# A change to a kernel

A Trainium2 kernel in Tile. Each change is traced through the code before it is run; then its result is given, and at the end why.

## The inputs

From the reference program:

~~~python
D_MODEL = 1024
BATCH = 1
SEQ = 512
DEPTH = 2
HEAD_DIM = 64
ROPE_THETA = 10000.0
NORM_EPS = 1e-6
PLE_DIM = 256
BLOCK = 128
A_HEADS = 8
IDX_HEADS = 8
IDX_DIM = 64
TOPK_MAX = 256
B_HEADS = 8
B_KV_HEADS = 2
B_WINDOW = 128
C_HEADS = 8
C_PATTERNS = ((128, 1), (512, 4), (2048, 16))
D_HEADS = 4
D_QK_DIM = 64
D_V_DIM = 128
A_WIDTH = A_HEADS * HEAD_DIM
B_WIDTH = B_HEADS * HEAD_DIM
C_WIDTH = C_HEADS * HEAD_DIM
D_WIDTH = D_HEADS * D_V_DIM
EVEN_SPLITS = (A_WIDTH, HEAD_DIM, HEAD_DIM, IDX_HEADS * IDX_DIM, IDX_DIM, IDX_HEADS, A_WIDTH,
               B_WIDTH, B_KV_HEADS * HEAD_DIM, B_KV_HEADS * HEAD_DIM, B_WIDTH)
ODD_SPLITS = (C_WIDTH, C_WIDTH, C_WIDTH, C_WIDTH,
              D_HEADS * 2 * D_QK_DIM, D_HEADS * 2 * D_QK_DIM, D_WIDTH, D_WIDTH)
kernel_name = 'hybrid_dsa_swa_dilated_diff_trunk'
~~~

The reference program's inputs, by name, type and shape:

~~~text
x: float32 [1, 512, 1024]
p: float32 [2, 1, 512, 256]
norm_gain: float32 [2, 1024]
w_in_even: float32 [1, 1024, 3016]
w_out_even: float32 [1, 1024, 1024]
a_q_gain: float32 [1, 64]
a_k_gain: float32 [1, 64]
idx_k_gain: float32 [1, 64]
b_q_gain: float32 [1, 64]
b_k_gain: float32 [1, 64]
b_sinks: float32 [1, 8]
w_in_odd: float32 [1, 1024, 4096]
w_out_odd: float32 [1, 1024, 1024]
c_q_gain: float32 [1, 64]
c_k_gain: float32 [1, 64]
d_q_gain: float32 [1, 64]
d_k_gain: float32 [1, 64]
d_lambda_q1: float32 [1, 64]
d_lambda_k1: float32 [1, 64]
d_lambda_q2: float32 [1, 64]
d_lambda_k2: float32 [1, 64]
d_subln_gain: float32 [1, 128]
ple_norm_gain: float32 [2, 1024]
w_ple_gate: float32 [2, 1024, 1024]
w_ple_proj: float32 [2, 256, 1024]
~~~

## The kernel

This version passes the check below.

~~~python
import math
from contextlib import ExitStack
import numpy as np
import concourse.bass as bass
import concourse.tile as tile
from concourse import mybir
from concourse._compat import with_exitstack
F32 = mybir.dt.float32
F32R = mybir.dt.float32r
AF = mybir.ActivationFunctionType
ALU = mybir.AluOpType
AX = mybir.AxisListType
P = 128
T = 512
NT = T // P
D = 1024
NK = D // P
HD = 64
EPS = 1e-6
BIG = 1.0e30
GONE = -3.0e38
BOOST = 0
NA = True
VECS = ("a_q_gain", "a_k_gain", "idx_k_gain", "b_q_gain", "b_k_gain", "c_q_gain", "c_k_gain", "d_q_gain", "d_k_gain",
        "d_lambda_q1", "d_lambda_k1", "d_lambda_q2", "d_lambda_k2")
CPACK = 1792
TOPK = 128
IDX_SCALE = 512.0 ** -0.5
LAMBDA_INIT = 0.8 - 0.6 * math.exp(-0.3)
EVEN = dict(aq=0, ak=512, av=576, iq=640, ik=1152, iw=1216, ag=1224, bq=1736, bk=2248, bv=2376, bg=2504)
ODD = dict(cq=0, ck=512, cv=1024, cg=1536, dq=2048, dk=2560, dv=3072, dg=3584)
@with_exitstack
def tile_trunk(ctx: ExitStack, tc: tile.TileContext, a: dict, out: bass.AP):
    nc = tc.nc
    PSUM = bass.MemoryType.PSUM
    const = ctx.enter_context(tc.tile_pool(name="const", bufs=1))
    sb = ctx.enter_context(tc.tile_pool(name="sb", bufs=2))
    ps = ctx.enter_context(tc.tile_pool(name="ps", bufs=1, space=PSUM))
    cnt = [0]
    def uid(s):
        cnt[0] += 1
        return f"{s}{cnt[0]}"
    def s_bank():
        return ps.tile([P, 512], F32, name=uid("sk"), tag="sk", bufs=2)
    def t_bank():
        return ps.tile([P, 512], F32, name=uid("tk"), tag="tk", bufs=1)
    def mm_bank():
        return ps.tile([P, 512], F32, name=uid("mm"), tag="mm", bufs=4)
    def o_bank():
        return ps.tile([P, 512], F32, name=uid("ob"), tag="ob", bufs=1)
    def slot(shape, dt=F32):
        return sb.tile(shape, dt, name=uid("slot"), tag="slot", bufs=5)
    def tmp(shape=(P, 512), tag="t", bufs=4, dt=F32):
        return sb.tile(list(shape), dt, name=uid(tag), tag=tag, bufs=bufs)
    def tiny(n, tag="tiny", bufs=8):
        return sb.tile([P, n], F32, name=uid(tag), tag=f"{tag}{n}", bufs=bufs)
    X = const.tile([P, NT, D], F32, name="X")
    def load_x(t):
        nc.sync.dma_start(out=X[:, t, :], in_=a["x"][0, t * P:(t + 1) * P, :])
    def gain_tile(src):
        g = sb.tile([P, D], F32, name=uid("gain"), tag="gain", bufs=1)
        nc.sync.dma_start(out=g, in_=src.partition_broadcast(P))
        return g
    cpack = const.tile([P, CPACK], F32, name="cpack")
    ident = const.tile([P, P], F32, name="ident")
    cs = cpack[:, 0:256].rearrange("p (t d) -> p t d", t=NT)
    sn = cpack[:, 256:512].rearrange("p (t d) -> p t d", t=NT)
    mcausal = cpack[:, 512:1024]
    mwin = cpack[:, 1024:1280]
    mdil = cpack[:, 1280:1792]
    vpack = const.tile([P, len(VECS) * HD + 8], F32, name="vpack")
    mhalf = const.tile([P, 8], F32, name="mhalf")
    nc.vector.memset(mhalf, -0.5)
    def vec(name):
        i = VECS.index(name)
        return vpack[:, i * HD:(i + 1) * HD]
    sinkp = vpack[:, len(VECS) * HD:]
    AT = const.tile([P, 2, NK, T], F32R, name="AT")
    Y = const.tile([P, NK, T], F32, name="Y")
    def hilo(hi, lo, src):
        nc.scalar.copy(out=hi, in_=src)
        nc.vector.tensor_tensor(out=lo, in0=src, in1=hi.bitcast(F32), op=ALU.subtract)
    def load_w(parts, kts):
        raws = []
        n = sum(w for _, w in parts)
        for kt in kts:
            raw = sb.tile([P, 512], F32, name=uid("raw"), tag="raw", bufs=4)
            o = 0
            for src, w in parts:
                nc.sync.dma_start(out=raw[:, o:o + w], in_=src[kt * P:(kt + 1) * P, :])
                o += w
            raws.append((kt, raw[:, :n]))
        return raws, n
    def split_w(raws_n):
        raws, n = raws_n
        pieces = []
        for kt, raw in raws:
            w2 = sb.tile([P, 2, 512], F32R, name=uid("w2"), tag="w2", bufs=8)
            hilo(w2[:, 0, :n], w2[:, 1, :n], raw)
            pieces.append((kt, w2))
        return pieces, n
    def weights(parts, kts):
        out_ = []
        for kt in kts:
            with tc.high_priority(offset=BOOST):
                ps_, n = split_w(load_w(parts, [kt]))
            out_ += ps_
        return out_, n
    gated = {}
    PASSES = ((0, 0), (0, 1), (1, 0))
    def proj_tok(pieces_n, evac, tiles=range(NT), order="kt", act=None):
        pieces, n = pieces_n
        act = AT if act is None else act
        banks = {}
        last = len(pieces) - 1
        def mms(t, i):
            kt, w2 = pieces[i]
            for c, (xa, wa) in enumerate(PASSES):
                nc.tensor.matmul(banks[t][:, :n], act[:, xa, kt, t * P:(t + 1) * P], w2[:, wa, :n],
                                 start=(i == 0 and c == 0), stop=(i == last and c == 2))
        if order == "kt":
            for t in tiles:
                banks[t] = mm_bank()
            for i in range(last + 1):
                for t in tiles:
                    mms(t, i)
            for t in tiles:
                evac(t, banks[t])
        else:
            for t in tiles:
                banks[t] = mm_bank()
                for i in range(last + 1):
                    mms(t, i)
                evac(t, banks[t])
    def proj_gate(pieces_n, y0, done):
        pieces, n = pieces_n
        banks = [mm_bank() for _ in range(4)]
        last = len(pieces) - 1
        for i, (kt, w2) in enumerate(pieces):
            for m in range(4):
                for c, (xa, wa) in enumerate(PASSES):
                    nc.tensor.matmul(banks[m], w2[:, wa, m * P:(m + 1) * P], AT[:, xa, kt, :],
                                     start=(i == 0 and c == 0), stop=(i == last and c == 2))
        d = done * P
        for m in range(4):
            y = Y[:, y0 + m, :]
            th = tmp()
            nc.scalar.activation(out=th, in_=banks[m], func=AF.Tanh, scale=0.5)
            if done:
                nc.vector.scalar_tensor_tensor(out=th[:, :d], in0=th[:, :d], scalar=1.0, in1=banks[m][:, :d],
                                               op0=ALU.add, op1=ALU.mult)
            if done < NT:
                nc.vector.scalar_tensor_tensor(out=y[:, d:], in0=th[:, d:], scalar=1.0, in1=banks[m][:, d:],
                                               op0=ALU.add, op1=ALU.mult)
            if done:
                nc.vector.tensor_tensor(out=y[:, :d], in0=y[:, :d], in1=th[:, :d], op=ALU.mult)
        gated[y0] = True
    def rs_pow(ss, n, eps):
        e = tiny(n)
        nc.gpsimd.tensor_scalar(out=e, in0=ss, scalar1=1.0, scalar2=eps, op0=ALU.mult, op1=ALU.add)
        rs = tiny(n)
        nc.gpsimd.tensor_tensor(out=rs, in0=e, in1=mhalf[:, :n], op=ALU.pow)
        return rs
    def norm_tile(t, g):
        h = sb.tile([P, D], F32, name=uid("h"), tag="h", bufs=1)
        ss = tiny(1)
        nc.scalar.activation(out=h, in_=X[:, t, :], func=AF.Square, scale=1.0 / 32.0, accum_out=ss)
        rs = rs_pow(ss, 1, EPS)
        for half in range(2):
            c = slice(half * 512, half * 512 + 512)
            nc.vector.scalar_tensor_tensor(out=h[:, c], in0=X[:, t, c], scalar=rs[:, 0:1], in1=g[:, c],
                                           op0=ALU.mult, op1=ALU.mult)
            b = s_bank()
            for i in range(4):
                kt = half * 4 + i
                nc.tensor.transpose(b[:, i * P:(i + 1) * P], h[:, kt * P:(kt + 1) * P], ident)
            hs = slice(half * 4, half * 4 + 4)
            bv = b.rearrange("p (k n) -> p k n", k=4)
            hilo(AT[:, 0, hs, t * P:(t + 1) * P], AT[:, 1, hs, t * P:(t + 1) * P], bv)
    def rope_gain(name, qscale):
        tab = sb.tile([P, 2, NT, HD], F32, name=uid("tab"), tag="tab", bufs=3)
        rope_table(tab[:, 0], tab[:, 1], name, qscale)
        return tab
    def rope_table(tabc, tabs, name, qscale):
        g = vec(name)
        nc.vector.scalar_tensor_tensor(out=tabc, in0=cs, scalar=qscale,
                                       in1=g.unsqueeze(1).to_broadcast([P, NT, HD]), op0=ALU.mult, op1=ALU.mult)
        for half in range(2):
            lo, other = half * 32, 32 - half * 32
            nc.vector.scalar_tensor_tensor(out=tabs[:, :, lo:lo + 32], in0=sn[:, :, lo:lo + 32], scalar=qscale,
                                           in1=g[:, other:other + 32].unsqueeze(1).to_broadcast([P, NT, 32]),
                                           op0=ALU.mult, op1=ALU.mult)
    def rope(raw, nh, tabc, tabs, normed):
        if normed:
            sq = tmp()
            nc.scalar.activation(out=sq[:, :nh * HD], in_=raw, func=AF.Square)
            ss = tiny(nh)
            nc.vector.tensor_reduce(out=ss, in_=sq[:, :nh * HD].rearrange("p (h d) -> p h d", h=nh),
                                    axis=AX.X, op=ALU.add)
            rs = rs_pow(ss, nh, HD * EPS)
        else:
            rs = None
        t1 = tmp()
        t2 = tmp()
        nc.vector.tensor_tensor(out=t1[:, :nh * HD].rearrange("p (h d) -> p h d", h=nh),
                                in0=raw.rearrange("p (h d) -> p h d", h=nh), in1=tabc, op=ALU.mult)
        nc.vector.tensor_tensor(out=t2[:, :nh * HD].rearrange("p (h s d) -> p h s d", h=nh, s=2),
                                in0=raw.rearrange("p (h s d) -> p h s d", h=nh, s=2)[:, :, ::-1, :],
                                in1=tabs.rearrange("p h (s d) -> p h s d", s=2), op=ALU.mult)
        nc.vector.tensor_tensor(out=t1[:, :nh * HD], in0=t1[:, :nh * HD], in1=t2[:, :nh * HD], op=ALU.add)
        return t1, rs
    def head_evac(dst, tab, normed=True):
        def evac(t, bank):
            raw = tmp(tag="raww", bufs=2)
            nc.scalar.copy(out=raw, in_=bank)
            bc = [P, 8, HD]
            y, rs = rope(raw, 8, tab[0][:, t, :].unsqueeze(1).to_broadcast(bc),
                         tab[1][:, t, :].unsqueeze(1).to_broadcast(bc), normed)
            if normed:
                nc.vector.tensor_tensor(out=y.rearrange("p (h d) -> p h d", h=8),
                                        in0=y.rearrange("p (h d) -> p h d", h=8),
                                        in1=rs.unsqueeze(2).to_broadcast(bc), op=ALU.mult)
            b = t_bank()
            for i in range(4):
                nc.tensor.transpose(b[:, i * P:(i + 1) * P], y[:, i * P:(i + 1) * P], ident)
            nc.scalar.copy(out=dst[:, :, t * P:(t + 1) * P], in_=b.rearrange("p (k n) -> p k n", k=4))
        return evac
    def exp_rows(bank, o, n, mask, init, nm, den):
        pr = sb.tile([P, 512], F32, name=uid("pr"), tag="pr", bufs=6)
        nc.vector.tensor_tensor_reduce(out=pr[:, :n], in0=bank[:, o:o + n], in1=mask, scale=1.0,
                                       scalar=init, op0=ALU.add, op1=ALU.min, accum_out=nm)
        nc.scalar.activation(out=pr[:, :n], in_=pr[:, :n], func=AF.Exp, scale=-1.0, bias=nm,
                             accum_out=den)
        return pr
    def probs_t(prs, nkb):
        outs = []
        groups = [[0, 1]] if nkb * len(prs) <= 4 and len(prs) == 2 else [[j] for j in range(len(prs))]
        for grp in groups:
            b = t_bank()
            o = 0
            pt = sb.tile([P, 512], F32, name=uid("pt"), tag="pt", bufs=2)
            for j in grp:
                mine = []
                for kb in range(nkb):
                    nc.tensor.transpose(b[:, o:o + P], prs[j][:, kb * P:(kb + 1) * P], ident)
                    mine.append(pt[:, o:o + P])
                    o += P
                outs.append(mine)
            nc.scalar.copy(out=pt[:, :o], in_=b[:, :o])
        return outs
    def scores(qT, kT, p, qb, key0, n, hk):
        outs = []
        for j in range(2):
            bank = s_bank()
            off = 0
            rows = slice(64 * j, 64 * j + 64)
            nc.tensor.matmul(bank[:, off:off + n], qT[rows, p, qb * P:(qb + 1) * P],
                             kT(hk + j)[rows, key0 * P:key0 * P + n], start=True, stop=True)
            outs.append((bank, off))
        return outs
    def attend(qb, key0, qT, kT, V, mask, y0, sink=None, norm_act=False):
        nkb = qb + 1 - key0
        n = nkb * P
        ob = o_bank()
        for p in range(4):
            prs = []
            nm = tiny(2, tag="nm")
            den = tiny(2, tag="den")
            for j, (bank, off) in enumerate(scores(qT, kT, p, qb, key0, n, 2 * p)):
                h = 2 * p + j
                init = 3.0e38 if sink is None else sink[0][:, h:h + 1]
                prs.append(exp_rows(bank, off, n, mask[:, :n], init, nm[:, j:j + 1], den[:, j:j + 1]))
            if sink is not None:
                es = tiny(2, tag="es")
                nc.vector.tensor_tensor(out=es, in0=nm, in1=sink[1][:, 2 * p:2 * p + 2], op=ALU.add)
                nc.scalar.activation(out=es, in_=es, func=AF.Exp)
                nc.vector.tensor_tensor(out=den, in0=den, in1=es, op=ALU.add)
            r = tiny(2, tag="r")
            nc.vector.reciprocal(out=r, in_=den)
            for j in range(2):
                if norm_act:
                    nc.scalar.activation(out=prs[j][:, :n], in_=prs[j][:, :n], func=AF.Copy, scale=r[:, j:j + 1])
                else:
                    nc.vector.tensor_scalar(out=prs[j][:, :n], in0=prs[j][:, :n], scalar1=r[:, j:j + 1],
                                            scalar2=None, op0=ALU.mult)
            pts = probs_t(prs, nkb)
            for kb in range(nkb):
                for j in range(2):
                    nc.tensor.matmul(ob[64 * j:64 * j + 64, p * P:(p + 1) * P], V(2 * p + j, key0 + kb),
                                     pts[j][kb], start=(kb == 0), stop=(kb == nkb - 1))
        put_y(y0, qb, ob, 0.5)
    def put_y(y0, qb, bank, scale):
        ys = Y[:, y0:y0 + 4, qb * P:(qb + 1) * P]
        bv = bank.rearrange("p (k n) -> p k n", k=4)
        if gated.get(y0):
            nc.vector.scalar_tensor_tensor(out=ys, in0=bv, scalar=scale, in1=ys, op0=ALU.mult, op1=ALU.mult)
        else:
            nc.scalar.activation(out=ys, in_=bv, func=AF.Copy, scale=scale)
    def split_y(m):
        hilo(AT[:, 0, m, :], AT[:, 1, m, :], Y[:, m, :])
    def add_x(col):
        def evac(t, bank):
            nc.vector.tensor_tensor(out=X[:, t, col:col + 512], in0=X[:, t, col:col + 512], in1=bank, op=ALU.add)
        return evac
    def ple_pT(layer):
        pT = slot([P, 2, 2, T], F32R)
        for t in range(NT):
            pt_ = tmp()
            nc.sync.dma_start(out=pt_[:, :256], in_=a["p"][layer, 0, t * P:(t + 1) * P, :])
            b = t_bank()
            for i in range(2):
                nc.tensor.transpose(b[:, i * P:(i + 1) * P], pt_[:, i * P:(i + 1) * P], ident)
            bv = b[:, :256].rearrange("p (k n) -> p k n", k=2)
            hilo(pT[:, 0, :, t * P:(t + 1) * P], pT[:, 1, :, t * P:(t + 1) * P], bv)
        return pT
    def ple_half(layer, pT, c):
        pw = slot([P, NT, 512])
        wp = weights([(a["w_ple_proj"][layer][:, c * 512:(c + 1) * 512], 512)], range(2))
        def evac(t, bank):
            nc.scalar.copy(out=pw[:, t, :], in_=bank)
        proj_tok(wp, evac, act=pT)
        return pw
    def cols(w, o, n=512):
        return [(w[:, o:o + n], n)]
    def out_half(wout, y0, order):
        for c in range(2):
            w = weights(cols(wout, c * 512), range(y0, y0 + 4))
            if c == 0:
                for m in range(y0, y0 + 4):
                    split_y(m)
            proj_tok(w, add_x(c * 512), order="kt" if c == 0 else order)
    def ple(layer, pws, last):
        for c in range(2):
            w = weights(cols(a["w_ple_gate"][layer], c * 512), range(NK))
            def evac(t, bank, c=c):
                th = tmp()
                nc.scalar.activation(out=th, in_=bank, func=AF.Tanh, scale=0.5)
                nc.vector.scalar_tensor_tensor(out=th, in0=th, scalar=1.0, in1=pws[c][:, t, :],
                                               op0=ALU.add, op1=ALU.mult)
                xs = X[:, t, c * 512:(c + 1) * 512]
                nc.vector.scalar_tensor_tensor(out=xs, in0=th, scalar=0.5, in1=xs, op0=ALU.mult, op1=ALU.add)
                if last:
                    nc.sync.dma_start(out=out[0, t * P:(t + 1) * P, c * 512:(c + 1) * 512], in_=xs)
            proj_tok(w, evac, order="tok")
    def causal(qb):
        return mcausal[:, (3 - qb) * P:]
    we = a["w_in_even"][0]
    def ecols(k):
        return cols(we, EVEN[k])
    load_x(1)
    nc.sync.dma_start(out=ident, in_=a["c_ident"])
    gain = gain_tile(a["norm_gain"][0])
    wiq = load_w(ecols("iq"), range(4))
    load_x(2)
    norm_tile(1, gain)
    wiq, n = split_w(wiq)
    for kt in range(4, 8):
        wiq += split_w(load_w(ecols("iq"), [kt]))[0]
    wiq = (wiq, n)
    load_x(3)
    nc.sync.dma_start(out=cpack, in_=a["c_pack"])
    load_x(0)
    nc.sync.dma_start(out=vpack, in_=a["c_vecs"].partition_broadcast(P))
    wsm = []
    for i in range(2):
        wr = slot([P, 4, 512])
        nc.sync.dma_start(out=wr[:, :, :456], in_=a["w_small"][i * 512:(i + 1) * 512, :].rearrange("(k p) n -> p k n", p=P))
        wsm.append(wr)
    for t in (2, 3, 0):
        norm_tile(t, gain)
    iqT = slot([P, 4, T])
    proj_tok(wiq, head_evac(iqT, (cs, sn), normed=False), order="tok", tiles=(1, 2, 3))
    wsmall = split_w(([(kt, wsm[kt // 4][:, kt % 4, :456]) for kt in range(NK)], 456))
    ktab = Y[:, 0:4, :].rearrange("p a (b h d) -> p (a b) h d", b=2, h=4).rearrange("p (u t) h d -> p u t h d", u=2)
    for i, (gname, sc) in enumerate((("a_k_gain", 8.0), ("idx_k_gain", 8.0 * IDX_SCALE), ("b_k_gain", 8.0),
                                     ("b_k_gain", 8.0))):
        rope_table(ktab[:, 0, :, i, :], ktab[:, 1, :, i, :], gname, sc)
    kTe = slot([P, 4, T])
    Ve = const.tile([P, NT, 200], F32, name="Ve")
    def small_evac(t, bank):
        raw = tmp(tag="raww", bufs=2)
        nc.scalar.copy(out=raw[:, :256], in_=bank[:, :256])
        nc.scalar.copy(out=Ve[:, t, :], in_=bank[:, 256:456])
        y, rs = rope(raw[:, :256], 4, ktab[:, 0, t], ktab[:, 1, t], True)
        z = tmp()
        nc.vector.tensor_tensor(out=z.rearrange("p (h u d) -> p h u d", h=4, u=2),
                                in0=y[:, :256].rearrange("p (h d) -> p h d", h=4).unsqueeze(2).to_broadcast([P, 4, 2, HD]),
                                in1=rs.unsqueeze(2).unsqueeze(3).to_broadcast([P, 4, 2, HD]), op=ALU.mult)
        b = t_bank()
        for i in range(4):
            nc.tensor.transpose(b[:, i * P:(i + 1) * P], z[:, i * P:(i + 1) * P], ident)
        nc.scalar.copy(out=kTe[:, :, t * P:(t + 1) * P], in_=b.rearrange("p (k n) -> p k n", k=4))
    proj_tok(wsmall, small_evac, order="kt")
    def index(qb):
        n = (qb + 1) * P
        acc = sb.tile([P, n], F32, name=uid("acc"), tag=f"acc{qb}", bufs=1)
        for h in range(8):
            b = s_bank()
            rows = slice(64 * (h % 2), 64 * (h % 2) + 64)
            nc.tensor.matmul(b[:, :n], iqT[rows, h // 2, qb * P:(qb + 1) * P], kTe[rows, 1, :n],
                             start=True, stop=True)
            rel = tmp()
            nc.scalar.activation(out=rel[:, :n], in_=b[:, :n], func=AF.Relu)
            w = Ve[:, qb, 192 + h:193 + h]
            if h == 0:
                nc.vector.scalar_tensor_tensor(out=acc[:, :n], in0=rel[:, :n], scalar=w, in1=causal(qb),
                                               op0=ALU.mult, op1=ALU.subtract)
            else:
                nc.vector.scalar_tensor_tensor(out=acc[:, :n], in0=rel[:, :n], scalar=w, in1=acc[:, :n],
                                               op0=ALU.mult, op1=ALU.add)
        return acc
    def select(qb, acc):
        n = (qb + 1) * P
        for _ in range(TOPK // 8):
            m8 = tiny(8, tag="m8", bufs=2)
            nc.vector.max(out=m8, in_=acc[:, :n])
            nc.vector.match_replace(out=acc[:, :n], in_to_replace=m8, in_values=acc[:, :n], imm_value=GONE)
        nc.vector.tensor_scalar(out=acc[:, :n], in0=acc[:, :n], scalar1=0.5 * GONE, scalar2=BIG,
                                op0=ALU.is_gt, op1=ALU.mult)
        return acc
    tab_bq = rope_gain("b_q_gain", -1.0)
    tab_aq = rope_gain("a_q_gain", -1.0)
    sink = const.tile([P, 2, 8], F32, name="sink")
    nc.vector.tensor_copy(out=sink[:, 1, :], in_=sinkp)
    nc.vector.tensor_scalar(out=sink[:, 0, :], in0=sink[:, 1, :], scalar1=-1.0, scalar2=None, op0=ALU.mult)
    def attend_b(qb):
        k0 = max(0, qb - 1)
        attend(qb, k0, bqT, lambda h: kTe[:, 2 + h // 4, :], lambda h, kb: Ve[:, kb, 64 + 64 * (h // 4):128 + 64 * (h // 4)],
               mwin[:, 0:256] if qb else mwin[:, 128:256], 4, sink=(sink[:, 0, :], sink[:, 1, :]), norm_act=NA)
    def attend_a(qb, mask):
        attend(qb, 0, aqT, lambda h: kTe[:, 0, :], lambda h, kb: Ve[:, kb, 0:64], mask, 0, norm_act=NA)
    wbq = weights(ecols("bq"), range(NK))
    idx = {qb: index(qb) for qb in (1, 2, 3)}
    mA = {0: causal(0), 1: select(1, idx[1])}
    bqT = slot([P, 4, T])
    proj_tok(wbq, head_evac(bqT, (tab_bq[:, 0], tab_bq[:, 1])))
    waq = weights(ecols("aq"), range(NK))
    attend_b(0)
    attend_b(1)
    mA[2] = select(2, idx[2])
    aqT = slot([P, 4, T])
    proj_tok(waq, head_evac(aqT, (tab_aq[:, 0], tab_aq[:, 1])))
    wbg = weights(ecols("bg"), range(NK))
    attend_b(2)
    attend_b(3)
    attend_a(0, mA[0])
    attend_a(1, mA[1])
    mA[3] = select(3, idx[3])
    proj_gate(wbg, 4, 4)
    wag = weights(ecols("ag"), range(NK))
    attend_a(2, mA[2])
    proj_gate(wag, 0, 3)
    wo = a["w_out_even"][0]
    attend_a(3, mA[3])
    out_half(wo, 4, "kt")
    pT = ple_pT(0)
    pw0 = ple_half(0, pT, 0)
    pw1 = ple_half(0, pT, 1)
    pg = gain_tile(a["ple_norm_gain"][0])
    out_half(wo, 0, "tok")
    for t in range(NT):
        norm_tile(t, pg)
    gain = gain_tile(a["norm_gain"][1])
    ple(0, (pw0, pw1), False)
    for t in range(NT):
        norm_tile(t, gain)
    wd = a["w_in_odd"][0]
    def ocols(k):
        return cols(wd, ODD[k])
    tab_ck = rope_gain("c_k_gain", 8.0)
    tab_cq = rope_gain("c_q_gain", -1.0)
    tab_dk = rope_gain("d_k_gain", 8.0)
    tab_dq = rope_gain("d_q_gain", -1.0)
    lq = vpack[:, 9 * HD:13 * HD].rearrange("p (v d) -> p v d", v=4)
    lqv = lq.rearrange("p (u v) d -> p u v d", u=2)
    nc.vector.tensor_tensor(out=lqv[:, :, 0, :], in0=lqv[:, :, 0, :], in1=lqv[:, :, 1, :], op=ALU.mult)
    ld = const.tile([P, 2], F32, name="ld")
    nc.vector.tensor_reduce(out=ld, in_=lqv[:, :, 0, :], axis=AX.X, op=ALU.add)
    nc.scalar.activation(out=ld, in_=ld, func=AF.Exp)
    neglam = const.tile([P, 1], F32, name="neglam")
    nc.vector.tensor_tensor(out=neglam, in0=ld[:, 1:2], in1=ld[:, 0:1], op=ALU.subtract)
    nc.vector.tensor_scalar(out=neglam, in0=neglam, scalar1=-LAMBDA_INIT, scalar2=None, op0=ALU.add)
    subg = const.tile([P, 1], F32, name="subg")
    nc.sync.dma_start(out=subg, in_=a["d_subln_gain"][0].rearrange("(p o) -> p o", o=1))
    nc.vector.tensor_scalar(out=subg, in0=subg, scalar1=0.5 * (1.0 - LAMBDA_INIT) * 128.0 ** 0.5, scalar2=None, op0=ALU.mult)
    def v_evac(dst):
        def evac(t, bank):
            nc.scalar.copy(out=dst[:, t, :], in_=bank)
        return evac
    ckT = slot([P, 4, T])
    proj_tok(weights(ocols("ck"), range(NK)), head_evac(ckT, (tab_ck[:, 0], tab_ck[:, 1])), order="tok")
    cV = slot([P, NT, 512])
    proj_tok(weights(ocols("cv"), range(NK)), v_evac(cV))
    def attend_c(qb):
        attend(qb, 0, cqT, lambda h: ckT[:, h // 2, :], lambda h, kb: cV[:, kb, h * HD:(h + 1) * HD],
               mdil[:, (3 - qb) * P:], 0)
    def attend_d(qb):
        nkb = qb + 1
        n = nkb * P
        ob = o_bank()
        rr = tiny(8, tag="rr", bufs=3)
        for h in range(4):
            nm = tiny(2, tag="nm")
            den = tiny(2, tag="den")
            p1, p2 = [exp_rows(bank, off, n, causal(qb)[:, :n], 3.0e38, nm[:, j:j + 1], den[:, j:j + 1])
                      for j, (bank, off) in enumerate(scores(dqT, lambda x: dkT[:, x // 2, :], h, qb, 0, n, 2 * h))]
            nc.vector.reciprocal(out=rr[:, 2 * h:2 * h + 2], in_=den)
            kap = tiny(1, tag="kap")
            nc.vector.scalar_tensor_tensor(out=kap, in0=den[:, 0:1], scalar=neglam[:, 0:1],
                                           in1=rr[:, 2 * h + 1:2 * h + 2], op0=ALU.mult, op1=ALU.mult)
            nc.vector.scalar_tensor_tensor(out=p1[:, :n], in0=p2[:, :n], scalar=kap[:, 0:1], in1=p1[:, :n],
                                           op0=ALU.mult, op1=ALU.add)
            pts = probs_t([p1], nkb)[0]
            for kb in range(nkb):
                nc.tensor.matmul(ob[:, h * P:(h + 1) * P], pts[kb], dV[:, kb, h * P:(h + 1) * P],
                                 start=(kb == 0), stop=(kb == nkb - 1))
        ss = tiny(4, tag="ss4")
        od = tmp()
        for h in range(4):
            nc.scalar.activation(out=od[:, h * P:(h + 1) * P], in_=ob[:, h * P:(h + 1) * P], func=AF.Square,
                                 scale=rr[:, 2 * h:2 * h + 1], accum_out=ss[:, h:h + 1])
        rs = rs_pow(ss, 4, 128 * EPS)
        nc.vector.tensor_tensor(out=rs, in0=rs, in1=rr.rearrange("p (h c) -> p h c", c=2)[:, :, 0], op=ALU.mult)
        nc.vector.tensor_tensor(out=od.rearrange("p (h d) -> p h d", h=4), in0=ob.rearrange("p (h d) -> p h d", h=4),
                                in1=rs.unsqueeze(2).to_broadcast([P, 4, P]), op=ALU.mult)
        b = t_bank()
        for h in range(4):
            nc.tensor.transpose(b[:, h * P:(h + 1) * P], od[:, h * P:(h + 1) * P], ident)
        put_y(4, qb, b, subg[:, 0:1])
    wcq = weights(ocols("cq"), range(NK))
    gated.clear()
    cqT = slot([P, 4, T])
    proj_tok(wcq, head_evac(cqT, (tab_cq[:, 0], tab_cq[:, 1])))
    wdk = weights(ocols("dk"), range(NK))
    attend_c(0)
    attend_c(1)
    dkT = slot([P, 4, T])
    proj_tok(wdk, head_evac(dkT, (tab_dk[:, 0], tab_dk[:, 1])))
    wdv = weights(ocols("dv"), range(NK))
    attend_c(2)
    dV = slot([P, NT, 512])
    proj_tok(wdv, v_evac(dV))
    wcg = weights(ocols("cg"), range(NK))
    attend_c(3)
    proj_gate(wcg, 0, 4)
    dqT = slot([P, 4, T])
    proj_tok(weights(ocols("dq"), range(NK)), head_evac(dqT, (tab_dq[:, 0], tab_dq[:, 1])))
    wdg = weights(ocols("dg"), range(NK))
    wo = a["w_out_odd"][0]
    attend_d(0)
    attend_d(1)
    attend_d(2)
    proj_gate(wdg, 4, 3)
    attend_d(3)
    out_half(wo, 0, "kt")
    pT = ple_pT(1)
    pw0 = ple_half(1, pT, 0)
    pw1 = ple_half(1, pT, 1)
    pg = gain_tile(a["ple_norm_gain"][1])
    out_half(wo, 4, "tok")
    for t in range(NT):
        norm_tile(t, pg)
    ple(1, (pw0, pw1), True)
def _constants():
    half = HD // 2
    inv = np.float32(10000.0) ** (-np.arange(half, dtype=np.float32) / np.float32(half))
    ang = np.arange(T, dtype=np.float32)[:, None] * inv[None, :].astype(np.float32)
    cos, sin = np.cos(ang).astype(np.float32), np.sin(ang).astype(np.float32)
    p = np.arange(P)[:, None]
    c = np.arange(T)[None, :]
    delta = 3 * P + p - c
    causal = np.where(delta >= 0, 0.0, BIG).astype(np.float32)
    mult = (delta <= 128).astype(np.int64) + (delta % 4 == 0) + (delta % 16 == 0)
    ok = (delta >= 0) & (mult > 0)
    dilated = np.where(ok, -np.log(np.maximum(mult, 1)), BIG).astype(np.float32)
    dist = p + P - np.arange(2 * P)[None, :]
    window = np.where((dist >= 0) & (dist < 128), 0.0, BIG).astype(np.float32)
    def by_tile(m):
        return np.concatenate([m, m], axis=1).reshape(NT, P, HD).transpose(1, 0, 2).reshape(P, NT * HD)
    sgn = np.concatenate([-sin, sin], axis=1).reshape(NT, P, HD).transpose(1, 0, 2).reshape(P, NT * HD)
    pack = np.concatenate([by_tile(cos), sgn, causal, window, dilated], axis=1)
    return {"c_ident": np.eye(P, dtype=np.float32), "c_pack": np.ascontiguousarray(pack.astype(np.float32))}
def _layout(host):
    w = host["w_in_even"][0]
    parts = (("ak", 64), ("ik", 64), ("bk", 128), ("av", 64), ("bv", 128), ("iw", 8))
    more = {
        "w_small": np.ascontiguousarray(np.concatenate([w[:, EVEN[k]:EVEN[k] + n] for k, n in parts], axis=1)),
        "c_vecs": np.ascontiguousarray(np.concatenate([host[k][0] for k in VECS] + [host["b_sinks"][0]])),
    }
    kept = {k: v for k, v in host.items() if k not in VECS and k != "b_sinks"}
    return {**kept, **more, **_constants()}
def kernel(**inputs):
    import concourse.bacc as bacc
    from concourse.bass_utils import run_bass_kernel_spmd
    nc = bacc.Bacc("TRN2", target_bir_lowering=False, num_devices=1)
    host = {k: np.ascontiguousarray(v) for k, v in inputs.items()}
    host = _layout(host)
    arrays, aps = {}, {}
    for name, arr in host.items():
        arrays[f"in_{name}_dram"] = arr
        aps[name] = nc.dram_tensor(f"in_{name}_dram", arr.shape, mybir.dt.from_np(arr.dtype), kind="ExternalInput").ap()
    out = nc.dram_tensor("out_0_dram", (1, T, D), F32, kind="ExternalOutput").ap()
    with tile.TileContext(nc) as tc:
        tile_trunk(tc, aps, out)
    r = run_bass_kernel_spmd(nc, [arrays], core_ids=[0])
    return r.results[0]["out_0_dram"]
~~~

## The check

Each version is built for the chip and then run in the instruction-level simulator with its race detector on. The run must end, and the outputs must be finite and agree with the reference within bounds. A version can fail by a data race, a semaphore race, a deadlock, NaN or inf, wrong values, a read of memory that it has not written, or a refusal by the build. The simulator fills memory that was never written with NaN and refuses most reads of bytes that still belong to an earlier tile. Tile gives a tile its slot at its first write; tiles of one tag take their slots in the order in which the code first writes them, while other ready work may be reordered; a deadlock over slots is found when the kernel is built. The race detector takes semaphore waits and drains, with what follows from them, as order. Queue order serves between TensorE's matmuls and transposes, except in the row-tile case below; on another engine it does not order a compute instruction's write after an earlier compute instruction's read, whatever the distance. It also counts as data races, when nothing orders them, two engines on one PSUM bank and 32-partition quadrant, reads included; two matmuls from different row tiles of one tiling mode into one bank and quadrant; and two Pool instructions in which different Q7 cores both read or both write the same 16 partitions, the cores being counted from each operand's start partition. A wait on an engine's compute instruction covers its earlier compute instructions. Most reads of SBUF or PSUM bytes last written under another tensor's name are refused, padding included.

## Change 1, to the kernel above

~~~diff
--- before.py
+++ after.py
@@ -1,3 +1,4 @@
+import heapq
 import math
 from contextlib import ExitStack
 import numpy as np
@@ -10,6 +11,8 @@
 AF = mybir.ActivationFunctionType
 ALU = mybir.AluOpType
 AX = mybir.AxisListType
+PSUM = bass.MemoryType.PSUM
+DRAM = bass.MemoryType.DRAM
 P = 128
 T = 512
 NT = T // P
@@ -20,6 +23,7 @@
 BIG = 1.0e30
 GONE = -3.0e38
 BOOST = 0
+ATT = 0
 NA = True
 VECS = ("a_q_gain", "a_k_gain", "idx_k_gain", "b_q_gain", "b_k_gain", "c_q_gain", "c_k_gain", "d_q_gain", "d_k_gain",
         "d_lambda_q1", "d_lambda_k1", "d_lambda_q2", "d_lambda_k2")
@@ -29,10 +33,139 @@
 LAMBDA_INIT = 0.8 - 0.6 * math.exp(-0.3)
 EVEN = dict(aq=0, ak=512, av=576, iq=640, ik=1152, iw=1216, ag=1224, bq=1736, bk=2248, bv=2376, bg=2504)
 ODD = dict(cq=0, ck=512, cv=1024, cg=1536, dq=2048, dk=2560, dv=3072, dg=3584)
+class _Engine:
+    def __init__(self, program, name):
+        self.program, self.name = program, name
+    def __getattr__(self, method):
+        def call(*args, **kw):
+            self.program.add(self.name, method, args, kw)
+        return call
+class Program:
+    ENGINES = ("tensor", "vector", "scalar", "gpsimd", "sync")
+    LATENCY = {("scalar", "vector"): 141, ("scalar", "tensor"): 240, ("vector", "scalar"): 128, ("vector", "tensor"): 235,
+               ("tensor", "scalar"): 197, ("tensor", "vector"): 196, ("gpsimd", "vector"): 60, ("gpsimd", "scalar"): 60,
+               ("vector", "gpsimd"): 155, ("scalar", "gpsimd"): 61, ("vector", "vector"): 70, ("scalar", "scalar"): 70,
+               ("gpsimd", "gpsimd"): 96, ("tensor", "tensor"): 0}
+    def __init__(self, tc):
+        self.tc = tc
+        for e in self.ENGINES:
+            setattr(self, e, _Engine(self, e))
+        self.calls, self.cost, self.after = [], [], []
+        self.touched, self.users, self.rings = {}, {}, {}
+    @staticmethod
+    def _region(ap):
+        row = 1
+        for n in ap.tensor.shape[1:]:
+            row *= n
+        start, offset = divmod(ap.offset, row)
+        grain = 64 if row > 256 else 1
+        at = np.array([offset])
+        for step, n in list(ap.ap)[1:]:
+            if step:
+                at = (at[:, None] + np.arange(n) * step).ravel()
+        return ap.tensor.name, start, start + ap.ap[0][1], frozenset((at // grain).tolist())
+    @staticmethod
+    def _elements(ap):
+        n = 1
+        for _, c in list(ap.ap)[1:]:
+            n *= c
+        return n
+    def _price(self, engine, method, reads, writes):
+        n = max([self._elements(x) for x in writes] + [self._elements(x) for x in reads if x.space != DRAM] + [1])
+        if engine == "sync":
+            return 450
+        if engine == "gpsimd":
+            return 300 + 165 * n if method == "tensor_tensor" else 162
+        psum = any(x.space == PSUM for x in reads)
+        pointers = sum(self._elements(x) == 1 for x in reads) if n > 1 else 0
+        if engine == "scalar":
+            return (51 if psum else 93) + 0.834 * n + 93 * (pointers + len(writes) - 1)
+        if engine == "vector":
+            tensors = sum(self._elements(x) > 1 for x in reads)
+            fast = method == "tensor_scalar" and not psum
+            return 69 + (0.52 if fast else 1.042) * n + 61 * pointers
+        n = self._elements(writes[0])
+        if method == "transpose":
+            return 107
+        if reads[0].dtype == F32R:
+            return max(107, 0.422 * n)
+        return (134 / 128 if writes[0].ap[0][1] == 64 else 218 / 128) * n
+    def add(self, engine, method, args, kw):
+        i = len(self.calls)
+        self.calls.append((engine, method, args, kw))
+        aps = [(k, x) for k, x in list(enumerate(args)) + list(kw.items()) if isinstance(x, bass.AP)]
+        writes = [x for k, x in aps if k in (0, "out", "accum_out") and x.space != DRAM]
+        reads = [x for k, x in aps if k not in (0, "out", "accum_out") and x.space != DRAM]
+        self.cost.append(self._price(engine, method, reads, writes))
+        self.bytes = getattr(self, "bytes", {})
+        if engine == "sync":
+            self.bytes[i] = 4 * P * max(self._elements(x) for x in reads + writes)
+        after = set()
+        found = [(self._region(x), w) for w, xs in ((False, reads), (True, writes)) for x in xs]
+        for (name, p0, p1, at), w in found:
+            for j, v, q0, q1, there in self.touched.setdefault(name, []):
+                if (w or v) and p0 < q1 and q0 < p1 and not at.isdisjoint(there):
+                    after.add(j)
+        for (name, p0, p1, at), w in found:
+            old = self.touched[name]
+            if w:
+                old[:] = [o for o in old if not (p0 <= o[2] and o[3] <= p1 and o[4] <= at)]
+            old.append((i, w, p0, p1, at))
+        for x in reads + writes:
+            tile_ = x.tensor
+            if tile_.name not in self.users:
+                ring = self.rings.setdefault(str(tile_.cap_key), (tile_.bufs or tile_.tag_meta.bufs, []))
+                if len(ring[1]) >= ring[0]:
+                    after.update(self.users[ring[1][-ring[0]]])
+                ring[1].append(tile_.name)
+                self.users[tile_.name] = []
+            self.users[tile_.name].append(i)
+        after.discard(i)
+        self.after.append(after)
+    def order(self):
+        n = len(self.calls)
+        then = [[] for _ in range(n)]
+        left = [len(a) for a in self.after]
+        for i, a in enumerate(self.after):
+            for j in a:
+                then[j].append(i)
+        free = dict.fromkeys(self.ENGINES, 0.0)
+        ready = {e: [] for e in self.ENGINES}
+        later = {e: [] for e in self.ENGINES}
+        earliest = [0.0] * n
+        dma = 0.0
+        for i in range(n):
+            if not left[i]:
+                heapq.heappush(later[self.calls[i][0]], (0.0, i))
+        out = []
+        while len(out) < n:
+            t, e = min((max(free[e], 0.0 if ready[e] else later[e][0][0]), e) for e in self.ENGINES
+                       if ready[e] or later[e])
+            while later[e] and later[e][0][0] <= t:
+                heapq.heappush(ready[e], heapq.heappop(later[e])[1])
+            i = heapq.heappop(ready[e])
+            out.append(i)
+            end = free[e] = t + self.cost[i]
+            if e == "sync":
+                dma = max(dma, t + 600) + self.bytes[i] / 360.0
+                end = dma + 900
+            for j in then[i]:
+                earliest[j] = max(earliest[j], end + self.LATENCY.get((e, self.calls[j][0]), 100))
+                left[j] -= 1
+                if not left[j]:
+                    heapq.heappush(later[self.calls[j][0]], (earliest[j], j))
+        self.makespan = max(free.values())
+        return out
+    def issue(self):
+        nc = self.tc.nc
+        et = mybir.EngineType
+        with self.tc.manual_schedule(engines={et.PE, et.DVE, et.Activation, et.Pool, et.SP}):
+            for i in self.order():
+                engine, method, args, kw = self.calls[i]
+                getattr(getattr(nc, engine), method)(*args, **kw)
 @with_exitstack
 def tile_trunk(ctx: ExitStack, tc: tile.TileContext, a: dict, out: bass.AP):
-    nc = tc.nc
-    PSUM = bass.MemoryType.PSUM
+    nc = Program(tc)
     const = ctx.enter_context(tc.tile_pool(name="const", bufs=1))
     sb = ctx.enter_context(tc.tile_pool(name="sb", bufs=2))
     ps = ctx.enter_context(tc.tile_pool(name="ps", bufs=1, space=PSUM))
@@ -102,8 +235,7 @@
     def weights(parts, kts):
         out_ = []
         for kt in kts:
-            with tc.high_priority(offset=BOOST):
-                ps_, n = split_w(load_w(parts, [kt]))
+            ps_, n = split_w(load_w(parts, [kt]))
             out_ += ps_
         return out_, n
     gated = {}
@@ -561,6 +693,7 @@
     for t in range(NT):
         norm_tile(t, pg)
     ple(1, (pw0, pw1), True)
+    nc.issue()
 def _constants():
     half = HD // 2
     inv = np.float32(10000.0) ** (-np.arange(half, dtype=np.float32) / np.float32(half))
~~~

### Trace

Step 1, the diff in order.
- Hunk 1 imports heapq.
- Hunk 2 makes PSUM and DRAM module names.
- Hunk 3 adds `ATT = 0`, which no printed line reads.
- Hunk 4 adds `_Engine` and `Program`: every engine call is recorded, priced, given a predecessor set, reordered by a list scheduler, and issued inside `tc.manual_schedule` for PE, DVE, Activation, Pool and SP. It touches every tag ring through `rings`.
- Hunk 4 also replaces `nc = tc.nc` by `nc = Program(tc)`, so all kernel lines only record.
- Hunk 5 drops `tc.high_priority` around `split_w(load_w(...))`.
- Hunk 6 adds `nc.issue()` as the last line of the body.

Step 2, names and hunks 2, 3, 5, 6. `PSUM` is still found by `tile_pool(..., space=PSUM)`, now as a module name. `BOOST` is 0, so removing the priority block loses no offset. `nc.issue()` runs before the ExitStack closes the pools. No instruction is added or removed by these hunks.

Step 3, does the recorder sort operands rightly? `writes` takes key 0, `out` and `accum_out`; everything else is a read. `nc.tensor.matmul(banks[t][:, :n], ...)` writes argument 0. `activation(..., bias=nm, accum_out=den)` reads `bias`, writes `out` and `accum_out`. `match_replace(out=..., in_to_replace=m8, in_values=...)` reads both. `put_y` has `in1=ys` as a read and `out=ys` as a write. A DMA to `out` has its DRAM side filtered out and reads `xs`. The classification holds, given that a tile is a `bass.AP` over a tensor with `cap_key`; those builder attributes are not printed.

Step 4, can the grain lose a dependency? Rows over 256 elements are tracked in blocks of 64. A write of 32 elements, as in `tabs[:, :, lo:lo + 32]`, marks the whole 64-element block and may drop an older entry whose other half is still live. The dropped entry lies within `at`, and the preceding loop has already done `after.add(j)` for it because `w` is true. A later reader depends on the new write, which depends on the old one. Coarse blocks only add edges. The reversed half in `[:, :, ::-1, :]` has a negative step, and `offset + np.arange(n) * step` covers it. Data edges are therefore respected in the issue order.

Step 5, are slot edges respected? At the first use of a tile, `after.update(self.users[ring[1][-ring[0]]])` copies the users of the tile `bufs` places earlier. The copy holds only the users recorded up to that moment. Question: does any tag first touch tile k before the last recorded use of tile k - bufs?

Step 6, tag `slot`, bufs=5, in order: wsm0, wsm1, iqT, kTe, bqT, aqT, pT, pw0, pw1, ckT, cV, cqT, dkT, dV, dqT, pT, pw0, pw1.
- aqT looks back to wsm0, which `split_w` has read by then.
- pw1 (9th) looks back to kTe, whose last reader is in `attend_a(3, mA[3])`, recorded earlier.
- dqT (15th) looks back to ckT, last read in `attend_c(3)`, recorded earlier.
- The last pw1 looks back to dkT, last read in `attend_d(3)`, recorded earlier.
Every edge is complete, and at most one tile per residue is live, so five slots suffice.

Step 7, smaller tags. `w2`, bufs=8: each group of eight is first written after the preceding `proj_tok` or `proj_gate` has been recorded, for instance `wbg` after the aq projection and `wag` after `proj_gate(wbg, 4, 4)`. `gain`, bufs=1: each `gain_tile` follows the `norm_tile` calls on the former gain. `mm`, bufs=4: four banks are evacuated before the next four. These complete.

Step 8, tag `tab`, bufs=3, from `sb.tile([P, 2, NT, HD], ..., tag="tab", bufs=3)`. Order of first writes: tab_bq, tab_aq, tab_ck, tab_cq, tab_dk, tab_dq.
- tab_ck: ring length 2, no slot edge.
- tab_cq: looks back to tab_bq, whose reads in the bqT evacuation are recorded. Complete.
- tab_dk: looks back to tab_aq, reads recorded. Complete.
- tab_dq: looks back to tab_ck. At this point the recorded users of tab_ck are only its three writes by `rope_table`. Its reads come from `head_evac(ckT, (tab_ck[:, 0], tab_ck[:, 1]))`, which is recorded after `tab_dq = rope_gain("d_q_gain", -1.0)`.
So tab_dq is not made to follow the reads of tab_ck. Four tables are written before the first of them is read, in three slots.

Step 9, might `order()` still put tab_dq late by luck? Writes of the tables are `nc.vector.scalar_tensor_tensor`; reads are `nc.vector.tensor_tensor(... in1=tabc ...)` in `rope`. Both are in the vector heap, which pops the smallest index. When the first read of tab_ck becomes ready, the writes of tab_cq, tab_dk and tab_dq have been ready long before: they need `cpack`, `vpack` and the aq and bq evacuations, while the ck read needs the first norm of the next layer and the even layer's output. They also have smaller indices than that read. All of them are popped first, whatever the prices. Often tab_dq comes even earlier, once tab_ck's early writes have ended, while tab_bq and tab_aq still hold slots.

Step 10, consequence in the manual order. The vector sequence has the writes of tab_ck, tab_cq, tab_dk and tab_dq, then the first read of tab_ck. A fourth tile needs one of three slots. Each of the other three that is written is released only after its last reader, and those readers stand later on the same vector order. The write waits for a release which waits for an instruction behind the write. In the earlier code the same shortage was harmless, because the scheduler could leave the tab_dq write waiting and let the ck reads go first; `manual_schedule` for DVE fixes the order instead.

Step 11, remaining places. PSUM accumulation order within one accumulation group is kept by write-after-write edges on the same region. The pairs of 64-row score matmuls go to separate `s_bank` tiles, unchanged. No other ring fault was found.

Step 12, weighing. The tab_dq slot cycle is present on every order that `order()` can give, and it is met while the kernel is built, before any data question. The forecast is that the build would report a deadlock over the slots of tag `tab`. The unseen part is only how `manual_schedule` treats a blocked instruction.

Verdict before the run: it deadlocks (chance of passing: 5 in 100).

### Result

The version deadlocked.

~~~text
DeadlockException: Deadlock detected!
Tile tab866_938 (needed by I-2024, InstTensorScalarPtr from kernel.py::165) is waiting for a slot of tag 'tab' of pool 'sb' (bufs=3); all of that tag's slots are held by tab109_180, tab110_181, tab865_937.
Tile raw123_195 (needed by I-2034, InstDMACopy from kernel.py::165) is waiting for a slot of tag 'raw' of pool 'sb' (bufs=4); all of that tag's slots are held by raw115_187, raw117_189, raw119_191, raw121_193.
Tile mm195_267 (needed by I-2119, InstMatmult from kernel.py::165) is waiting for a slot of tag 'mm' of pool 'ps' (bufs=4); all of that tag's slots are held by mm69_140, mm70_141, mm71_142, mm72_143.
If the tiles on a line above must be live at the same time, raise bufs= for their tag or give some of them another tag.
  line 736, in kernel: with tile.TileContext(nc) as tc:
~~~

## Trying a fix

Counting `uid` calls makes tab109 and tab110 `tab_bq` and `tab_aq`, tab865 `tab_ck`, and tab866 `tab_cq`, not step 8's `tab_dq`. mm69 to mm72 are the small projection's banks; mm195 opens the bq projection that must free tab109. `add` puts the slot edge only on a tile's first recorded user. `rope_table` writes `tabc`, then two disjoint halves of `tabs`; those halves carry no edge, so `order()` can likely issue one before tab109's reads. A repair must give every user of a tile the edge. Transposes into separate bank columns share this slip and are covered. Step 8's fault remains too: record `tab_dq` after the ck reads; a fourth 2 KiB buffer would strain SBUF.

~~~diff
--- before.py
+++ after.py
@@ -52,5 +52,5 @@
             setattr(self, e, _Engine(self, e))
         self.calls, self.cost, self.after = [], [], []
-        self.touched, self.users, self.rings = {}, {}, {}
+        self.touched, self.users, self.rings, self.slots = {}, {}, {}, {}
     @staticmethod
     def _region(ap):
@@ -116,8 +116,8 @@
             if tile_.name not in self.users:
                 ring = self.rings.setdefault(str(tile_.cap_key), (tile_.bufs or tile_.tag_meta.bufs, []))
-                if len(ring[1]) >= ring[0]:
-                    after.update(self.users[ring[1][-ring[0]]])
+                self.slots[tile_.name] = self.users[ring[1][-ring[0]]] if len(ring[1]) >= ring[0] else []
                 ring[1].append(tile_.name)
                 self.users[tile_.name] = []
+            after.update(self.slots[tile_.name])
             self.users[tile_.name].append(i)
         after.discard(i)
@@ -603,5 +603,4 @@
     tab_cq = rope_gain("c_q_gain", -1.0)
     tab_dk = rope_gain("d_k_gain", 8.0)
-    tab_dq = rope_gain("d_q_gain", -1.0)
     lq = vpack[:, 9 * HD:13 * HD].rearrange("p (v d) -> p v d", v=4)
     lqv = lq.rearrange("p (u v) d -> p u v d", u=2)
@@ -622,4 +621,5 @@
     ckT = slot([P, 4, T])
     proj_tok(weights(ocols("ck"), range(NK)), head_evac(ckT, (tab_ck[:, 0], tab_ck[:, 1])), order="tok")
+    tab_dq = rope_gain("d_q_gain", -1.0)
     cV = slot([P, NT, 512])
     proj_tok(weights(ocols("cv"), range(NK)), v_evac(cV))
~~~

Every access to a tile now follows all users of the tile `bufs` places earlier, so each ring has at most `bufs` live tiles at any point of the issue order. `tab_dq` looks back to a finished `tab_ck`. Edges still point only backward, and space is unchanged. The remaining risks are interleaved accumulation groups in one `ob` bank, which the column-wise tracker does not separate, and how the manual schedule treats slots across engines. Both look smaller than the repaired fault. Chance of passing: 80 in 100.

The patched version passed the check.

The pass confirms the joint patch; its two repairs were not tested separately, and the patched version was not run on a chip. It cures the fault for the check. "A repair must give every user of a tile the edge" is too strong: accesses with no predecessor within the tile suffice, and the other edges are redundant. "Those halves carry no edge" holds for the slot edge only: both halves wait for the packs, and they share the tracker's 64-element blocks, so the second follows the first. Recording `tab_dq` later gives up its priority; edges added once recording has ended could spare the move.

## Why change 1 failed

The rule comes from the message: a tile needs a free slot of its tag. Slots are given at a tile's first write in the issued order, which need not be the first recorded one. The message shows a write of `tab_cq` that needs a slot while `tab_bq` still waits for its reads; a slot edge on all three writes would have kept them behind those reads. Before `Program`, Tile's own scheduler chose the order and could leave the write waiting while the earlier tables were read and released.

On a chip. The build stops while the instructions are being ordered, so no program exists and nothing reaches a chip.

The trace in hindsight. Right outcome, wrong tile and wrong mechanism; the trace found the right code, the slot edges.
Step 8 decided it. Its "Complete" for `tab_cq` is false: one write of three had the edge. Its "Complete" for `tab_dk` is false for the same reason.
Step 6, "Every edge is complete": aqT, for instance, is written four times and only the first write had a slot edge.
Step 9, "they need `cpack`, `vpack` and the aq and bq evacuations": the first `tabs` write of `tab_cq` needed only the packs, and the second only the packs and the first.
Step 10 makes the fourth tile of the blocked set `tab_dq`, and step 12 repeats this; the cycle met in the build was that of `tab_cq`.
Step 11, "No other ring fault was found": this one stood.
The snapshot gap for `tab_dq` is real in the code. No run tested it alone; the patched version closes it by recording `tab_dq` after the ck projection. The doubt about `manual_schedule` is settled: the build stops.

To carry over. When a change records instructions and fixes their order by hand, check that the slot-reuse edge reaches every access of the new tile that has no predecessor within that tile, and covers every user of the old tile.
